# A change to a kernel

A Trainium2 kernel in Tile. Each change is traced through the code before it is run; then its result is given, and at the end why.

## The inputs

From the reference program:

~~~python
D_MODEL = 1024
BATCH = 1
SEQ = 256
DEPTH = 2
MEM_LEN = 256
HEAD_DIM = 64
LRU_WIDTH = 256
LRU_BLOCKS = 4
LRU_BLOCK = LRU_WIDTH // LRU_BLOCKS
CONV_WIDTH = 4
LRU_C = 8.0
FOX_HEADS = 8
FOX_WIDTH = FOX_HEADS * HEAD_DIM
RET_HEADS = 4
RET_WIDTH = RET_HEADS * HEAD_DIM
MIX_WIDTH = LRU_WIDTH + FOX_WIDTH + RET_WIDTH
SPLIT_SIZES = (LRU_WIDTH, LRU_WIDTH, FOX_WIDTH, FOX_WIDTH, FOX_WIDTH, FOX_HEADS, RET_WIDTH, RET_WIDTH, RET_WIDTH, RET_WIDTH)
IN_WIDTH = sum(SPLIT_SIZES)
CROSS_HEADS = 4
CROSS_HEAD_DIM = D_MODEL // CROSS_HEADS
D_FF = ((8 * D_MODEL + 3 * 256 - 1) // (3 * 256)) * 256
Q_BLOCK = 128
RET_CHUNK = 128
ROPE_THETA = 10000.0
EPS = 1e-6
kernel_name = 'hymba_style_lru_fox_retention_hybrid'
~~~

The reference program's inputs, by name, type and shape:

~~~text
x: float32 [1, 256, 1024]
mem: float32 [1, 256, 1024]
positions: int32 [1, 256]
pre_mix_g: float32 [2, 1024]
post_mix_g: float32 [2, 1024]
w_in: float32 [2, 1024, 3080]
conv_w: float32 [2, 4, 256]
conv_b: float32 [2, 256]
w_rg: float32 [2, 4, 64, 64]
b_rg: float32 [2, 256]
w_ig: float32 [2, 4, 64, 64]
b_ig: float32 [2, 256]
lru_lambda: float32 [2, 256]
fox_b_f: float32 [2, 8]
w_out: float32 [2, 1024, 1024]
pre_cross_g: float32 [2, 1024]
post_cross_g: float32 [2, 1024]
mem_norm_g: float32 [1024]
w_cq: float32 [2, 1024, 1024]
w_ck: float32 [2, 1024, 1024]
w_cv: float32 [2, 1024, 1024]
w_co: float32 [2, 1024, 1024]
pre_ffn_g: float32 [2, 1024]
post_ffn_g: float32 [2, 1024]
w_gate: float32 [2, 1024, 2816]
w_up: float32 [2, 1024, 2816]
w_down: float32 [2, 2816, 1024]
~~~

## The kernel

This version passes the check below. Parts that the changes do not touch are left out, as marked.

~~~python
import heapq
from contextlib import ExitStack
import ml_dtypes
import numpy as np
import concourse.bass as bass
import concourse.tile as tile
from concourse import mybir
from concourse._compat import with_exitstack
F32 = mybir.dt.float32
F32R = mybir.dt.float32r
BF16 = mybir.dt.bfloat16
I32 = mybir.dt.int32
AF = mybir.ActivationFunctionType
ALU = mybir.AluOpType
AX = mybir.AxisListType.X
P = 128
D = 1024
KC = D // P
SEQ = 256
NT = SEQ // P
DEPTH = 2
# ... lines 22 to 24 left out
NEG = -1e30
HD = 64
RAW_BUFS = 5
SPLIT_BUFS = 8
WORK_BUFS = 21
# ... lines 30 to 46 stand in the diff
G_MEM, G_CROSS, G_FFN = 16, 24, 40
L_CW, L_CB, L_BR, L_BI, L_LAM = 56, 72, 76, 80, 84
N_ROWS = 88
def _constants():
    i = np.arange(P)
    gamma = 1.0 - np.exp2(-5.0 - np.arange(4, dtype=np.float64))
    diff = np.arange(SEQ)[None, None, :] - i[:, None, None]
# ... lines 54 to 57 left out
    mask = np.concatenate([m, m, m, m, z, m, z, m, np.eye(P)], axis=1)
    f = [np.eye(P), i[:, None] <= i[None, :], np.ones((P, P)), dec.reshape(P, -1), inv]
    return [np.asarray(x, np.float32) for x in f], mask.astype(ml_dtypes.bfloat16)
def _pack(inp):
    (eye, tri, ones, dec, inv), mask = _constants()
    pack = np.zeros((P, C_END), np.float32)
    pack[:, C_ID:C_ID + P] = eye
    pack[:, C_TRI:C_TRI + P] = tri
    pack[:, C_ONE:C_ONE + P] = ones
    pack[:, C_DEC:C_INV] = dec
    pack[:, C_INV:C_BD] = inv
    pack[0:N_FIRST, C_R1:C_R1 + P] = inp["pre_mix_g"].reshape(-1, P)
    for r0, name in ((G_MEM, "mem_norm_g"), (G_CROSS, "pre_cross_g"), (G_FFN, "pre_ffn_g"), (L_CW, "conv_w"),
# ... lines 71 to 77 stand in the diff
        for h in range(2):
            bd[h, :, :, g, :, h, :] = w[:, :, h].transpose(2, 0, 1, 3)
    return pack, mask
def _pieces(total, bits):
    parts, rest = [], total
    for b in bits:
        q = np.floor(rest * 2.0 ** b) / 2.0 ** b
        parts.append(float(q))
        rest -= q
    parts.append(float(rest))
    return parts
def _span(ap):
    lo = ap.offset
    hi = lo + 1 + sum((n - 1) * abs(st) for st, n in list(ap.ap)[1:])
    return ap.tensor.name, lo, hi
def _size(ap):
    return int(np.prod(ap.shape[1:]))
class Flow:
    def __init__(self):
        self.clock = {"PE": 0.0, "ACT": 0.0, "DVE": 0.0, "POOL": 0.0, "DMA": 0.0}
        self.seq, self.tasks, self.pumps, self.written, self.hold = 0, [], [], {}, 0
        self.free = {}
    @property
    def now(self):
        return self.clock["PE"]
    def write(self, ap, t):
        name, lo, hi = _span(ap)
        old = [w for w in self.written.get(name, []) if not (lo <= w[0] and w[1] <= hi)]
        self.written[name] = old + [(lo, hi, t)]
    def ready(self, ap):
        name, lo, hi = _span(ap)
        return max((t for a, b, t in self.written.get(name, []) if a < hi and lo < b), default=0.0)
    def issue(self, engine, cost, outs, ins, latency=0.15):
        start = max([self.clock[engine]] + [self.ready(x) for x in ins] + [self.free.get(o.tensor.name, 0.0) for o in outs])
        if start > self.clock[engine] + 0.3 and self.clock[engine] > self.now - 1: print("STALL", engine, round(self.clock[engine],2), round(start - self.clock[engine],2), [getattr(o.tensor,"name","?") for o in outs], round(self.now,2))
        self.clock[engine] = start + cost
        for o in outs:
            self.write(o, start + cost + latency)
    def _push(self, gen, wait):
        if isinstance(wait, (int, float)):
            at = self.now + wait
        else:
            at = max(self.ready(x) for x in (wait if isinstance(wait, list) else [wait]))
        self.seq += 1
        heapq.heappush(self.tasks, (at, self.seq, gen))
    def spawn(self, gen, wait=0.0):
        self._push(gen, wait)
        self.run()
    def run(self):
        while self.tasks and self.tasks[0][0] <= self.now:
            _, _, gen = heapq.heappop(self.tasks)
            wait = next(gen, None)
            if wait is not None:
                self._push(gen, wait)
# ... lines 132 to 135 left out
    def need(self, cond):
        while not cond():
            assert self.tasks, "nothing left that could bring this about"
            self.clock["PE"] = max(self.now, self.tasks[0][0])
            self.tick()
TABLES = {AF.Tanh: 0, AF.Exp: 0, AF.Sin: 1, AF.Sqrt: 2}
class Engine:
    def __init__(self, eng, name, flow):
        self.eng, self.name, self.flow, self.table = eng, name, flow, AF.Tanh
    def __getattr__(self, op):
        fn = getattr(self.eng, op)
        def call(*args, **kw):
            aps = [x for x in list(args) + [v for k, v in kw.items() if k not in ("out", "accum_out")]
                   if hasattr(x, "tensor")]
            outs = [kw[k] for k in ("out", "accum_out") if k in kw]
            if "out" not in kw:
                outs.append(aps.pop(0))
# ... lines 153 to 161 stand in the diff
            fn(*args, **kw)
        return call
    def cost(self, op, outs, ins, kw):
        n = max(_size(x) for x in outs + ins[:1])
        if self.name == "ACT":
            f = ([x for x in kw["funcs"] if x in TABLES] or [self.table])[0]
            load, self.table = 1.3 * (TABLES.get(f) != TABLES.get(self.table)), f
            return load + 0.1 + n * 0.833e-3 + 0.09 * ("accum_out" in kw) + 0.09 * (len(ins) > 1)
        if self.name == "POOL":
# ... lines 171 to 174 left out
            return 0.15 + n * (0.9e-3 if kw.get("op1") is not None else 3.4e-3)
        if op == "reciprocal":
            return 0.06 + n * 6.3e-3
        psum = any(x.space == bass.MemoryType.PSUM for x in outs + ins)
        one = op in ("tensor_copy", "tensor_scalar", "memset") and not psum
        return 0.13 + n * (0.52e-3 if one else 1.04e-3)
class Block:
    def __init__(self, src, n, nk, per=None):
        self.src, self.n, self.nk = src.rearrange("(c p) n -> p c n", p=P), n, nk
# ... lines 184 to 186 left out
        self.parts, self.uses = {}, {}
# ... lines 188 to 191 left out
def decoder(ctx: ExitStack, tc: tile.TileContext, a, out):
    nc = tc.nc
    flow = Flow()
    V, S, PO = Engine(nc.vector, "DVE", flow), Engine(nc.scalar, "ACT", flow), Engine(nc.gpsimd, "POOL", flow)
    SY = Engine(nc.sync, "SP", flow)
    cp = ctx.enter_context(tc.tile_pool(name="const", bufs=1))
    wp = ctx.enter_context(tc.tile_pool(name="weights", bufs=1))
    kp = ctx.enter_context(tc.tile_pool(name="work", bufs=1))
# ... lines 200 to 206 left out
    def work(shape, dt=F32, n="w"):
        return kp.tile(shape, dt, tag="w", name=nm(n), bufs=WORK_BUFS)
# ... lines 209 to 212 left out
    def const(shape, dt=F32, n="c"):
        return cp.tile(shape, dt, tag=nm(n), name=nm(n))
    def matmul(out_ap, lhsT, rhs, start, stop):
        nc.tensor.matmul(out_ap, lhsT, rhs, start=start, stop=stop)
        passes = 4 if lhsT.dtype == F32 else 1
        flow.issue("PE", max(_size(out_ap) * passes, 256) / 2400.0 + 0.003, [out_ap], [lhsT, rhs])
# ... lines 219 to 224 left out
    def root(out_ap, x, t, y):
        V.tensor_scalar(t.bitcast(I32), x.bitcast(I32), 1, None, op0=ALU.logical_shift_right)
        V.tensor_scalar(y.bitcast(I32), t.bitcast(I32), -1, 0x5F3759DF, op0=ALU.mult, op1=ALU.add)
        s = 1.0
        for _ in range(3):
            V.tensor_tensor(t, y, y, op=ALU.mult)
            V.tensor_tensor(t, t, x, op=ALU.mult)
            V.scalar_tensor_tensor(y, t, -3.0 * s * s, y, op0=ALU.add, op1=ALU.mult)
            s = -2.0 * s * s * s
        V.scalar_tensor_tensor(out_ap, y, 1.0 / s, x, op0=ALU.mult, op1=ALU.mult)
    def softplus(out_ap, x, n):
        ab, e, d, w, w2, q = (small([P, n], n=k) for k in ("ab", "e", "d", "aw", "aw2", "aq"))
        V.scalar_tensor_tensor(ab, x, -1.0, x, op0=ALU.mult, op1=ALU.max)
        S.activation(e, ab, AF.Exp, bias=0.0, scale=-1.0)
        PO.tensor_scalar(d, e, 2.0, None, op0=ALU.add)
        yield d
        V.reciprocal(d, d)
        PO.tensor_tensor(w, e, d, op=ALU.mult)
        PO.tensor_tensor(w2, w, w, op=ALU.mult)
        PO.tensor_scalar(q, w2, 2.0 / 17.0, 2.0 / 15.0, op0=ALU.mult, op1=ALU.add)
        for k in range(6, -1, -1):
            PO.tensor_tensor(q, q, w2, op=ALU.mult)
            PO.tensor_scalar(q, q, 2.0 / (2 * k + 1), None, op0=ALU.add)
        PO.tensor_tensor(q, q, w, op=ALU.mult)
        PO.tensor_scalar(ab, x, 0.0, None, op0=ALU.max)
        PO.tensor_tensor(out_ap, ab, q, op=ALU.add)
    def pick(out_ap, ins):
        c, r = flow.clock, max(flow.ready(x) for x in ins)
# ... lines 253 to 261 stand in the diff
        matmul(ps_ap, xl, wh, False, last)
    def half(ap, c):
        return ap[:, SEQ * c:SEQ * c + SEQ]
    def halves(ap, n=2):
        return ap.rearrange("p (c i) -> p c i", c=n)
    def transposes(src_list):
        b = bank("tr")
# ... lines 269 to 273 left out
    plan, at = [], {"load": 0, "split": 0, "slots": 0, "use": 0}
    spare = []
    freed = {"raw": [0.0] * RAW_BUFS, "split": [0.0] * SPLIT_BUFS}
    def columns(w, c0, n, per=None):
        b = Block(w[:, c0:c0 + n], n, KC, per)
        plan.extend((b, i) for i in range(KC // b.per))
        return b
    def rowblock(w, r0, ks, side=False):
        bs = []
        for k in ks:
            b = Block(w[r0 + k * P:r0 + (k + 1) * P, :], D, 1)
            b.side = side
# ... lines 286 to 293 stand in the diff
            flow.free[rv.tensor.name] = freed["raw"].pop(0)
# ... lines 295 to 300 stand in the diff
        side = spare and b.side
        if at["slots"] == SPLIT_BUFS and not side:
            return
        c = flow.clock
        idle = max(c["ACT"], flow.ready(b.parts[i]) - 0.5) < c["PE"] + SLACK and c["DVE"] < c["PE"] + 2 * SLACK
        lead = at["split"] - at["use"] - 1
        here = flow.ready(b.parts[i]) < c["PE"] + SLACK
        if force or (idle and not flow.hold) or (here and lead < (LEAD if not flow.hold else HOLD_LEAD)):
            m = b.per * b.n
            if side:
                b.slot = spare.pop()
                hi, lo = (kp.tile([P, D], F32R, tag=f"mt{x}{b.slot}", name=nm(x), bufs=1) for x in "hl")
            else:
# ... lines 314 to 321 stand in the diff
            at["split"] += 1
    def weights(b, k, total, sl=None):
        i = b.piece(k)
        while not isinstance(b.parts.get(i), tuple):
            before = dict(at)
            pump(True)
            assert before != at, "the stream of weights is stuck"
        at["use"] = max(at["use"], b.index[i])
        c = b.uses[i] = b.uses.get(i, 0) + 1
        if c == total * b.per:
            if b.slot is None:
                at["slots"] -= 1
                freed["split"].append(flow.now + 0.6)
            else:
                spare.append(b.slot)
        o = (k % b.per) * b.n
        lo_, hi_ = (0, b.n) if sl is None else (sl.start, sl.stop)
        return tuple(x[:, o + lo_:o + hi_] for x in b.parts[i])
    def project(x, b):
        q = bank("acc")
        for k in range(KC):
            wh, wl = weights(b, k, NT)
            mm3(q[:, 0:b.n], x[0][:, k, :], x[1][:, k, :], wh, wl, k == 0, k == KC - 1)
            flow.tick()
        return q
    def project_t(x, b):
        q = bank("acc")
        for c in range(2):
            for k in range(KC):
                wh, wl = weights(b, k, 2, slice(P * c, P * c + P))
                mm3(halves(half(q, c)), wh, wl, x[0][:, :, k, :], x[1][:, :, k, :], k == 0, k == KC - 1)
                flow.tick()
        return q
    X = [const([P, D], n="x") for _ in range(NT)]
# ... lines 356 to 362 stand in the diff
    identb = maskb[:, 1024:1024 + P]
    minus_half = const([P, 4], n="mh")
# ... lines 365 to 374 stand in the diff
        while not nrm[1].done:
            yield 0.5
        PO.dma_start(out=posi, in_=a["positions"][0].rearrange("(t p) -> p t", p=P))
        PO.dma_start(out=cst[:, C_DEC:C_END], in_=a["pack"][:, C_DEC:C_END])
        for t in range(NT):
            PO.dma_start(out=msrc[t], in_=a["mem"][0, t * P:(t + 1) * P, :])
        state["loaded"] = True
    def rotary_tables():
        posf = small([P, NT])
        V.tensor_copy(posf, posi)
        ang, n1, n2, s, s2, m = (work([P, NT, 32], n="ang") for _ in range(6))
        inv = cst[:, C_INV:C_BD]
        for t in range(NT):
            PO.tensor_scalar(ang[:, t, :], inv, posf[:, t:t + 1], None, op0=ALU.mult)
# ... lines 389 to 391 left out
        t1, t2, t3, t4, t5, t6 = _pieces(big, (-8, 0, 8, 16, 24))
        d1, d2, d3 = _pieces(two_pi, (8, 19))
        def rint(dst, src, f):
            PO.tensor_scalar(dst, src, f, magic, op0=ALU.mult, op1=ALU.add)
            PO.tensor_scalar(dst, dst, -magic, None, op0=ALU.add)
        def less(dst, src, n, part):
            PO.tensor_scalar(m, n, -part, None, op0=ALU.mult)
# ... lines 399 to 410 stand in the diff
        V.scalar_tensor_tensor(s2, s, -1.0, s, op0=ALU.mult, op1=ALU.max)
        V.tensor_scalar(s2, s2, -1.0, float(np.pi / 2), op0=ALU.mult, op1=ALU.add)
        S.activation(sinb, s, AF.Sin, bias=0.0, scale=1.0)
        S.activation(cosb, s2, AF.Sin, bias=0.0, scale=1.0)
    def load_post(name, l):
        g = kp.tile([P, D], F32, tag="gpost", name=nm("gpost"), bufs=1)
        PO.dma_start(out=g, in_=a[name][l].partition_broadcast(P))
        return g
    def pair(key):
        return tuple(kp.tile([P, NT, KC, P], F32R, tag=key + x, name=nm(key + x), bufs=1) for x in "hl")
    def mixed():
        return [tuple(kp.tile([P, KC, P], F32R, tag=f"mt{x}{t}", name=nm("mt" + x), bufs=1) for x in "hl")
                for t in range(NT)]
    xt_all, mem_all = pair("xt"), pair("mem")
# ... lines 425 to 431 stand in the diff
        xg = work([P, 4, P], n="xg")
        gb = cols[:, g0 + 4 * half:g0 + 4 * half + 4].unsqueeze(2).to_broadcast([P, 4, P])
        V.tensor_tensor(xg, quads(b), gb, op=ALU.mult)
        S.copy(h, xg)
        return l, xg, h
    def rest(l, xg, h):
        V.tensor_tensor(l, xg, h, op=ALU.subtract)
    def start_norm(nrm, pr, t):
        nrm.x = tuple(x[:, t] for x in pr)
        nrm.rs = small([P, 1], n="rstd")
    def scale_norm(nrm, src):
        ss = small([P, 1], n="ss")
        junk = kp.tile([P, D], BF16, tag="junk", name=nm("junk"), bufs=1)
        S.activation(junk, src, AF.Square, bias=0.0, scale=D ** -0.5, accum_out=ss)
        PO.tensor_scalar(ss, ss, EPS, None, op0=ALU.add)
        rsqrt(nrm.rs, ss)
# ... lines 448 to 464 stand in the diff
        for c in range(2):
            junk = kp.tile([P, D], BF16, tag="junk", name=nm("junk"), bufs=1)
            S.activation(junk[:, 0:512], dn[c], AF.Square, bias=0.0, scale=D ** -0.5, accum_out=sq[:, c:c + 1])
        y = [work([P, 512], n="y") for c in range(2)]
        for c, sl in enumerate(cut):
            V.tensor_tensor(y[c], dn[c], g[:, sl], op=ALU.mult)
        V.scalar_tensor_tensor(ss, sq[:, 0:1], eps, sq[:, 1:2], op0=ALU.add, op1=ALU.add)
        rsqrt(rs, ss)
        if not last:
            start_norm(nrm, xt_all, t)
        flow.hold += t in HOLD
        yield POST_WAIT
        for c, sl in enumerate(cut):
            V.scalar_tensor_tensor(X[t][:, sl], y[c], rs, X[t][:, sl], op0=ALU.mult, op1=ALU.add)
            if last:
                SY.dma_start(out=out[0, t * P:(t + 1) * P, sl], in_=X[t][:, sl])
        todo = []
        for c, sl in enumerate(cut if not last else []):
            yield X[t][:, sl]
            todo.append(flip_half(nrm, X[t], g0, c))
        for r in todo:
            rest(*r)
        flow.hold -= t in HOLD
        if last:
            nrm.done = 1
            return
        scale_norm(nrm, X[t])
    def rows_product(lhs, blocks, ks, ready, spawn_post, ahead=2):
        dn = [[None] * 2 for _ in range(NT)]
        def step(t, ki, c):
# ... lines 495 to 497 left out
            flow.need(lambda: ready(t, k))
            sl = slice(512 * c, 512 * c + 512)
            wh, wl = weights(blocks[ki], 0, 2 * NT, sl)
            mm3(dn[t][c], lhs[t][0][:, k, :], lhs[t][1][:, k, :], wh, wl, ki == 0, ki == KC - 1)
# ... lines 502 to 504 left out
                for c in range(2):
                    step(t, ki, c)
        late = range(ahead, KC)
        for t in range(NT):
            for ki, c in ([(ki, c) for c in range(2) for ki in late] if t < NT - 1 else
# ... lines 510 to 516 stand in the diff
        lf, cum, kT, qT = [None] * NT, [None] * NT, [None] * NT, [None] * NT
        rs = [None] * NT
        def use_fv_hi(t, q):
            S.activation(v[t][:, 256:512], q[:, 0:256], AF.Copy, bias=0.0, scale=rs[t])
            z, lf[t], cum[t] = small([P, 8], n="z"), small([P, 8], n="lf"), small([P, 8], n="cum")
            V.scalar_tensor_tensor(z, q[:, 256:264], rs[t], bf[:, l, :], op0=ALU.mult, op1=ALU.add)
            V.tensor_scalar(z, z, -1.0, None, op0=ALU.mult)
            yield from softplus(lf[t], z, 8)
# ... lines 525 to 530 left out
        def use_fv_lo(t, q):
            S.activation(v[t][:, 0:256], q[:, 0:256], AF.Copy, bias=0.0, scale=rs[t])
            got["v", t] = 1
            return
            yield
        def augmented(t, q, scale, c_col, sign, dst):
            aug = work([P, 8, 66], n="aug")
            qv = q.rearrange("p (h d) -> p h d", h=8)
            if scale is None:
# ... lines 540 to 546 stand in the diff
            yield aug
            for g in range(2):
                b = transposes([aug[:, 4 * g + j, :] for j in range(4)])
                r = work([P, 4, P], n="augT")
                S.copy(r[0:66], quads(b[0:66, :]))
                dst.append(r)
        def use_fk(t, q):
            kT[t] = []
            yield from augmented(t, q, None, 64, 1.0, kT[t])
            got["k", t] = 1
        def use_fq(t, q):
            qT[t] = []
            yield from augmented(t, q, HD ** -0.5, 65, -1.0, qT[t])
            while not all((x, s) in got for x in "kv" for s in range(t + 1)):
                yield 0.3
            if t > 0:
                while ("fo", t - 1) not in got:
                    yield 0.3
            yield from fox(t)
        def fox(t):
# ... lines 567 to 570 left out
            state = []
            def logits(g, hs):
# ... lines 573 to 584 left out
                for i in range(nh):
                    S.activation(e[:, i * w1:(i + 1) * w1], b[:, i * w1:(i + 1) * w1], AF.Exp,
                                 bias=mx[:, h0 + i:h0 + i + 1], scale=1.0, accum_out=rsum[:, h0 + i:h0 + i + 1])
# ... lines 588 to 612 left out
            V.reciprocal(ri, rsum)
            o = work([P, 8, HD], n="fo")
# ... lines 615 to 620 left out
            split(mt[t][0][:, 2:6, :], mt[t][1][:, 2:6, :], quads(tb))
            for k in range(2, 6):
                got["mt", t, k] = 1
        lxp, lyT = [None], [None]
        def use_lru(t, q):
            s = work([P, 512], n="lxy")
# ... lines 627 to 633 stand in the diff
            S.copy(lyT[0][:, :, t * P:(t + 1) * P], tb[:, 2:4, :])
            if t == NT - 1:
                yield from lru()
        def lru():
            x, ly = lxp[0], lyT[0]
            xc, g = work([P, 2, SEQ], n="xc"), work([P, 2, SEQ], n="lg")
            tr, ti = work([P, 2, SEQ], n="lr"), work([P, 2, SEQ], n="li")
            S.activation(g, ly, AF.Square, bias=0.0, scale=1.0)
            for c in range(2):
# ... lines 643 to 646 left out
                V.tensor_scalar(xc[:, c, :], x[:, c, 3:3 + SEQ], cw(3), cols[:, ob:ob + 1], op0=ALU.mult, op1=ALU.add)
                for j in range(3):
                    V.scalar_tensor_tensor(xc[:, c, :], x[:, c, j:j + SEQ], cw(j), xc[:, c, :], op0=ALU.mult,
                                           op1=ALU.add)
                yield 1.0
            PO.tensor_scalar(g, g, 0.044715, 1.0, op0=ALU.mult, op1=ALU.add)
            PO.tensor_tensor(g, g, ly, op=ALU.mult)
            yield xc
            for gate, dst in ((0, tr), (1, ti)):
                b = bank("gate")
                for c in range(2):
                    matmul(b[:, c * SEQ:(c + 1) * SEQ], bd[:, l, gate, c, :], xc[:, c, :], True, True)
                for c in range(2):
                    o = 4 * gate + 2 * l + c
                    S.activation(dst[:, c, :], b[:, c * SEQ:(c + 1) * SEQ], AF.Tanh, bias=hb[:, o:o + 1], scale=0.5)
# ... lines 662 to 678 stand in the diff
            V.scalar_tensor_tensor(u, ti, 1.0, xc, op0=ALU.add, op1=ALU.mult)
            S.activation(t2, t2, AF.Sqrt, bias=0.0, scale=-1.0)
            PO.tensor_tensor(u, u, r, op=ALU.mult)
            PO.tensor_tensor(u, u, t2, op=ALU.mult)
            yield u
            h = t2
            for c in range(2):
                V.tensor_tensor_scan(h[:, c, :], av[:, c, :], u[:, c, :], 0.0, op0=ALU.mult, op1=ALU.add)
            V.scalar_tensor_tensor(g, g, 1.0, ly, op0=ALU.add, op1=ALU.mult)
            yield [g, h]
            V.scalar_tensor_tensor(h, h, 0.5, g, op0=ALU.mult, op1=ALU.mult)
            yield h
            for t in range(NT):
                split(mt[t][0][:, 0:2, :], mt[t][1][:, 0:2, :], h[:, :, t * P:(t + 1) * P])
                got["mt", t, 0] = got["mt", t, 1] = 1
        rT, rv, rw, sc = [None] * NT, [None] * NT, [None] * NT, {}
        def use_rqk(t, q):
            qv = q.rearrange("p (h d) -> p h d", h=8)
            x1, x2 = qv[:, :, 0:32], qv[:, :, 32:64]
            co = cosb[:, t, :].unsqueeze(1).to_broadcast([P, 8, 32])
            si = sinb[:, t, :].unsqueeze(1).to_broadcast([P, 8, 32])
            ab, rot = work([P, 2, 8, 32], n="rab"), work([P, 8, HD], n="rot")
            for lo, (f, g, op) in enumerate(((co, si, ALU.subtract), (si, co, ALU.add))):
                V.scalar_tensor_tensor(ab[:, 0], x1, rs[t], f, op0=ALU.mult, op1=ALU.mult)
                V.scalar_tensor_tensor(ab[:, 1], x2, rs[t], g, op0=ALU.mult, op1=ALU.mult)
                V.tensor_tensor(rot[:, :, 32 * lo:32 * lo + 32], ab[:, 0], ab[:, 1], op=op)
# ... lines 705 to 707 left out
            rT[t] = work([P, 4, P], n="rT")
            S.copy(rT[t], quads(tb))
            yield rT[t]
            for e in range(2):
# ... lines 712 to 717 left out
                s = work([P, 4, P], n="rsc")
# ... lines 719 to 726 left out
        def use_rvg(t, q):
# ... lines 728 to 734 left out
            while not (("sc", t) in got and all(("rv", s) in got for s in range(t + 1))):
# ... lines 736 to 743 left out
            V.tensor_reduce(mu, y, axis=AX, op=ALU.add)
            V.tensor_scalar(mu, mu, 1.0 / HD, None, op0=ALU.mult)
            yc, sq = work([P, 4, HD], n="yc"), work([P, 4, HD], n="ysq")
            V.tensor_tensor(yc, y, mu.unsqueeze(2).to_broadcast([P, 4, HD]), op=ALU.subtract)
            V.tensor_tensor(sq, yc, yc, op=ALU.mult)
            V.tensor_reduce(var, sq, axis=AX, op=ALU.add)
            V.tensor_scalar(var, var, 1.0 / HD, EPS, op0=ALU.mult, op1=ALU.add)
            rsqrt(rn, var)
            yield 0.0
            V.scalar_tensor_tensor(yc, rw[t].rearrange("p (h d) -> p h d", h=4), rh, yc, op0=ALU.mult, op1=ALU.mult)
            yield rn
            V.tensor_tensor(yc, yc, rn.unsqueeze(2).to_broadcast([P, 4, HD]), op=ALU.mult)
            yield yc
            yf = yc.rearrange("p h d -> p (h d)")
# ... lines 758 to 771 stand in the diff
        split(h, l, src)
        return h, l
    def memory_keys(blk, h):
        return parts(project_t(mem_all, blk["ck", h]), "mkT")
    def cross(xt, kt, blk):
        ot = mixed()
        got, v, et = {}, {}, {}
        def scores(h, q):
            qh, ql = parts(q, "cqT")
            yield [qh, ql] + list(kt[h])
            b = bank("clg")
            for t in range(NT):
                for c in range(2):
                    x = slice(SEQ * c + P * t, SEQ * c + P * t + P)
                    mm3(half(b, t), qh[:, x], ql[:, x], half(kt[h][0], c), half(kt[h][1], c), c == 0, c == 1)
            mx, rsum = small([P, 2], n="cmx"), small([P, 2], n="crs")
            V.tensor_reduce(mx, halves(b), axis=AX, op=ALU.max, negate=True)
            e = work([P, 512], n="ce")
            for t in range(NT):
                f = xt[t].by[1.0 / 16.0]
                V.tensor_tensor(mx[:, t:t + 1], mx[:, t:t + 1], f, op=ALU.mult)
                S.activation(half(e, t), half(b, t), AF.Exp, bias=mx[:, t:t + 1], scale=f, accum_out=rsum[:, t:t + 1])
# ... lines 794 to 830 left out
    def ffn(xt, blk, make_post):
        gt, got = {}, {}
        dn = [[None] * 2 for _ in range(NT)]
        def first():
# ... lines 835 to 860 left out
        def hidden(c):
# ... lines 862 to 864 left out
            V.tensor_tensor(halves(gs), halves(qg), got["rs"].unsqueeze(1).to_broadcast([P, 2, SEQ]), op=ALU.mult)
# ... lines 866 to 870 left out
            for t in range(NT):
                for k in range(2):
                    o = SEQ * k + P * t
                    gt[t, 4 + 2 * (c - 1) + k] = tuple(x[:, o:o + P] for x in (h, l))
        def step(t, k, cc):
# ... lines 876 to 878 left out
            wh, wl = weights(blk["down", k], 0, 2 * NT, slice(512 * cc, 512 * cc + 512))
            mm3(dn[t][cc], gt[t, k][0], gt[t, k][1], wh, wl, k == 0, k == FK - 1)
            flow.tick()
        first()
        spare.extend(range(NT))
        for c in range(1, FB):
            if c == FB - 1:
                spawn_post = make_post()
            hidden(c)
            for k in blk["down_at", c]:
# ... lines 889 to 891 left out
        late = blk["down_at", FB]
        for t in range(NT):
            for k, cc in ([(k, cc) for cc in range(2) for k in late] if t < NT - 1 else
                          [(k, cc) for k in late for cc in range(2)]):
# ... lines 896 to 927 stand in the diff
        transpose(tb[:, 0:N_ROWS - N_FIRST], rows2)
        V.tensor_copy(cols[:, N_FIRST:N_ROWS], tb[:, 0:N_ROWS - N_FIRST])
# ... lines 930 to 986 stand in the diff
        nrm = [Norm() for _ in range(NT)]
        rows_product(mt, b["out"], b["mix_ks"], ready, poster(g, nrm, G_CROSS + 8 * l))
        ot, ready = cross(nrm, kt, b)
        g = load_post("post_cross_g", l)
        nrm = [Norm() for _ in range(NT)]
        rows_product(ot, b["co"], list(range(KC)), ready, poster(g, nrm, G_FFN + 8 * l))
        nxt = [Norm() for _ in range(NT)]
        ffn(nrm, b, lambda: poster(load_post("post_ffn_g", l), nxt, G_MIX + 8 * (l + 1), last))
        nrm = nxt
    flow.need(lambda: all(n.done for n in nrm))
_INS = ["x", "mem", "positions", "post_mix_g", "w_in", "w_out", "post_cross_g", "w_cq", "w_ck", "w_cv", "w_co",
        "post_ffn_g", "w_gate", "w_up", "w_down"]
def kernel(**inputs):
    import concourse.bacc as bacc
    from concourse.bass_utils import run_bass_kernel_spmd
    nc = bacc.Bacc("TRN2", target_bir_lowering=False, num_devices=1)
    inputs = {n: np.asarray(v) for n, v in inputs.items()}
    data = {n: np.ascontiguousarray(inputs[n]) for n in _INS}
    data["pack"], data["mask"] = _pack(inputs)
# ... lines 1006 to 1014 left out
~~~

## The check

Each version is built for the chip and then run in the instruction-level simulator with its race detector on. The run must end, and the outputs must be finite and agree with the reference within bounds. A version can fail by a data race, a semaphore race, a deadlock, NaN or inf, wrong values, a read of memory that it has not written, or a refusal by the build. The simulator fills memory that was never written with NaN and refuses most reads of bytes that still belong to an earlier tile. Tile gives a tile its slot at its first write; tiles of one tag take their slots in the order in which the code first writes them, while other ready work may be reordered; a deadlock over slots is found when the kernel is built.

## Change 1, to the kernel above

~~~diff
--- before.py
+++ after.py
@@ -30,17 +30,18 @@
 PIECE = 1056
 SLACK = 1.6
 WARM = 7
+WARM2 = 4
 LEAD = 4
 LATE = 6
 HOLD = (0,)
 POST_WAIT = 0.0
-MEM_WAIT = 5.0
+MEM_AT = (35.0, 45.0)
 FK = DFF // P
 FB = 1 + (DFF - 512) // SEQ
 HOLD_LEAD = 1
 POOL_GAIN = 0.3
-C_ID, C_R1, C_FIRST = 0, 128, 256
-C_TRI, C_ONE, C_R2, C_BF, C_SOON = 256, 384, 512, 640, 656
+C_ID, C_R1, C_BF, C_FIRST = 0, 128, 256, 272
+C_TRI, C_ONE, C_R2, C_SOON = 272, 400, 528, 656
 C_DEC, C_INV, C_BD, C_END = 656, 1680, 1712, 2736
 G_MIX = 0
 N_FIRST = 16
@@ -71,7 +72,7 @@
                      (L_CB, "conv_b"), (L_BR, "b_rg"), (L_BI, "b_ig"), (L_LAM, "lru_lambda")):
         v = inp[name].reshape(-1, P)
         pack[r0 - N_FIRST:r0 - N_FIRST + v.shape[0], C_R2:C_R2 + P] = v
-    pack[:, C_BF:C_SOON] = inp["fox_b_f"].reshape(1, -1)
+    pack[:, C_BF:C_FIRST] = inp["fox_b_f"].reshape(1, -1)
     bd = pack[:, C_BD:C_END].reshape(2, 64, DEPTH, 2, 2, 2, 64)
     for g, name in enumerate(("w_rg", "w_ig")):
         w = inp[name].reshape(DEPTH, 2, 2, 64, 64)
@@ -153,9 +154,12 @@
             if "dma" in op:
                 fn(*args, **kw)
                 f = self.flow
-                t = max(f.clock["DMA"], f.now, f.free.get(outs[0].tensor.name, 0.0) + 1.5)
+                if self.name == "POOL":
+                    f.issue("POOL", 1.05, [], [])
+                t = max(f.clock["DMA"], max(f.now, f.clock.get(self.name, 0.0),
+                                            f.free.get(outs[0].tensor.name, 0.0)) + 1.1)
                 f.clock["DMA"] = t + outs[0].nbytes() / 370e3
-                f.write(outs[0], f.clock["DMA"] + 2.0)
+                f.write(outs[0], f.clock["DMA"] + 1.3)
                 return
             cost = self.cost(op, outs, aps, dict(kw, funcs=[x for x in args if isinstance(x, AF)]))
             self.flow.issue(self.name, cost, outs, aps)
@@ -253,9 +257,15 @@
         kw = {"op": ALU.add}
         end = {e: max(c[e.name], r) + e.cost("tensor_tensor", [out_ap], ins, kw) for e in (V, PO)}
         return PO if end[PO] + POOL_GAIN < end[V] else V
-    def split(hi, lo, src, any_engine=False):
+    def split(hi, lo, src, any_engine=False, later=None):
+        def low(eng=None):
+            eng = eng or (pick(lo, [src, hi]) if any_engine else V)
+            eng.tensor_tensor(lo, src, hi, op=ALU.subtract)
         S.copy(hi, src)
-        (pick(lo, [src, hi]) if any_engine else V).tensor_tensor(lo, src, hi, op=ALU.subtract)
+        if later is None:
+            low()
+        else:
+            later.append(low)
     def mm3(ps_ap, xh, xl, wh, wl, first, last):
         matmul(ps_ap, xh, wh, first, False)
         matmul(ps_ap, xh, wl, False, False)
@@ -286,8 +296,34 @@
             plan.append((b, 0))
             bs.append(b)
         return bs
-    def pump(force=False):
-        while at["load"] < len(plan) and at["load"] - at["split"] < RAW_BUFS:
+    blks = []
+    for l in range(DEPTH):
+        b = {}
+        for name, c0, n in (("fv_hi", 1792, 264), ("fk", 1024, 512), ("lru", 0, 512), ("fv_lo", 1536, 256),
+                            ("fq", 512, 512), ("rqk", 2056, 512), ("rvg", 2568, 512)):
+            b[name] = columns(a["w_in"][l], c0, n, 2 if not blks and not b else None)
+        for h in (0, 1):
+            b["ck", h] = columns(a["w_ck"][l], SEQ * h, SEQ)
+        b["mix_ks"] = [0, 1, 2, 3, 4, 5, 6, 7]
+        b["out"] = rowblock(a["w_out"][l], 0, b["mix_ks"])
+        b["cv", 0] = columns(a["w_cv"][l], 0, 512)
+        for n, h in (("cq", 0), ("cq", 1), ("ck", 2), ("ck", 3), ("cq", 2), ("cq", 3)):
+            b[n, h] = columns(a["w_" + n][l], SEQ * h, SEQ)
+        b["cv", 1] = columns(a["w_cv"][l], 512, 512)
+        b["co"] = rowblock(a["w_co"][l], 0, range(KC))
+        rows = list(range(FK))
+        for c in range(FB):
+            c0, n = (0, 512) if c == 0 else (512 + SEQ * (c - 1), SEQ)
+            b["gate", c], b["up", c] = (columns(a[w][l], c0, n) for w in ("w_gate", "w_up"))
+            if c > 0:
+                b["down_at", c] = [k for k in range(2 * c + 2) if k in rows and k < FK - LATE]
+                rows = [k for k in rows if k not in b["down_at", c]]
+                b.update(zip([("down", k) for k in b["down_at", c]], rowblock(a["w_down"][l], 0, b["down_at", c], True)))
+        b["down_at", FB] = rows
+        b.update(zip([("down", k) for k in rows], rowblock(a["w_down"][l], 0, rows, True)))
+        blks.append(b)
+    def load(n):
+        while at["load"] < len(plan) and at["load"] - at["split"] < n:
             b, i = plan[at["load"]]
             raw = wp.tile([P, PIECE], F32, tag="raw", name=nm("raw"), bufs=RAW_BUFS)
             rv = raw[:, 0:b.per * b.n]
@@ -295,6 +331,8 @@
             SY.dma_start(out=rv.rearrange("p (c n) -> p c n", c=b.per), in_=b.src[:, i * b.per:(i + 1) * b.per, :])
             b.parts[i] = rv
             at["load"] += 1
+    def pump(force=False, later=None):
+        load(RAW_BUFS)
         if at["split"] == at["load"]:
             return
         b, i = plan[at["split"]]
@@ -314,8 +352,8 @@
                 hi, lo = (wp.tile([P, PIECE], F32R, tag=x, name=nm(x), bufs=SPLIT_BUFS) for x in ("hi", "lo"))
                 at["slots"] += 1
                 flow.free[hi.tensor.name] = flow.free[lo.tensor.name] = freed["split"].pop(0)
-            split(hi[:, 0:m], lo[:, 0:m], b.parts[i], True)
-            freed["raw"].append(flow.ready(lo))
+            split(hi[:, 0:m], lo[:, 0:m], b.parts[i], True, later)
+            freed["raw"].append(flow.ready(lo) or flow.ready(hi) + 2.0)
             b.parts[i] = (hi, lo)
             b.index = getattr(b, "index", {})
             b.index[i] = at["split"]
@@ -356,7 +394,7 @@
     cst = const([P, C_END], n="cst")
     ident, tri, ones = (cst[:, c:c + P] for c in (C_ID, C_TRI, C_ONE))
     rows1, rows2 = cst[0:N_FIRST, C_R1:C_R1 + P], cst[0:N_ROWS - N_FIRST, C_R2:C_R2 + P]
-    bf = cst[:, C_BF:C_SOON].rearrange("p (l h) -> p l h", l=DEPTH)
+    bf = cst[:, C_BF:C_FIRST].rearrange("p (l h) -> p l h", l=DEPTH)
     dec = cst[:, C_DEC:C_INV].rearrange("p (q e d i) -> p e d q i", q=2, e=2, d=2)
     bd = cst[:, C_BD:C_END].rearrange("p (l g c j) -> p l g c j", l=DEPTH, g=2, c=2)
     maskb = const([P, 1024 + P], BF16, n="maskb")
@@ -365,10 +403,14 @@
     cols = const([P, N_ROWS], n="cols")
     posi = const([P, NT], I32, n="posi")
     cosb, sinb = const([P, NT, 32], n="cos"), const([P, NT, 32], n="sin")
-    sp2, hb = const([P, 4], n="sp2"), const([P, 8], n="hb")
+    spl, hb = const([P, 8], n="spl"), const([P, 8], n="hb")
+    sp2, sp4 = spl[:, 0:4], spl[:, 4:8]
     S.dma_start(out=cst[:, 0:C_FIRST], in_=a["pack"][:, 0:C_FIRST])
     for c in range(2):
         SY.dma_start(out=X[0][:, 512 * c:512 * c + 512], in_=a["x"][0, 0:P, 512 * c:512 * c + 512])
+    load(2)
+    SY.dma_start(out=X[1], in_=a["x"][0, P:2 * P, :])
+    load(RAW_BUFS)
     PO.memset(minus_half, -0.5)
     state = {"loaded": False}
     def late_loads():
@@ -399,12 +441,16 @@
             PO.tensor_tensor(dst, src, m, op=ALU.add)
         rint(n1, ang, 1.0 / big)
         less(s, ang, n1, t1)
+        yield s
         less(s, s, n1, t2)
         less(s, s, n1, t3)
+        yield s
         less(s2, s, n1, t4 + t5 + t6)
         rint(n2, s2, 1.0 / two_pi)
+        yield n2
         for n, part in ((n2, d1), (n1, t4), (n2, d2), (n1, t5), (n2, d3), (n1, t6)):
             less(s, s, n, part)
+            yield s
         lim = 3.1415925
         PO.tensor_scalar(s, s, lim, -lim, op0=ALU.min, op1=ALU.max)
         yield s
@@ -425,7 +471,7 @@
     msrc = [kp.tile([P, D], F32, tag=f"mtl{t}", name=nm("msrc"), bufs=1) for t in range(NT)]
     class Norm:
         def __init__(self):
-            self.rs, self.by, self.done = None, {}, 0
+            self.rs, self.by, self.done, self.scaled = None, {}, 0, False
     def flip_half(nrm, src, g0, half):
         h, l = (x[:, 4 * half:4 * half + 4, :] for x in nrm.x)
         b = transposes([src[:, (4 * half + j) * P:(4 * half + j + 1) * P] for j in range(4)])
@@ -448,17 +494,10 @@
         for f in (0.5, 1.0 / 16.0):
             nrm.by[f] = small([P, 1], n="f")
             PO.tensor_scalar(nrm.by[f], nrm.rs, f, None, op0=ALU.mult)
+        nrm.scaled = True
         nrm.eps = small([P, 1], n="eps")
         PO.tensor_scalar(nrm.eps, ss, 4.0 * EPS, None, op0=ALU.mult)
         nrm.done = 1
-    def transpose_norm(nrm, src, g0, pr, t, wait=0.0):
-        start_norm(nrm, pr, t)
-        for half in range(2):
-            r = flip_half(nrm, src, g0, half)
-            rest(*r)
-            if wait:
-                yield wait
-        scale_norm(nrm, src)
     def post(t, dn, g, nrm, g0, last=False, eps=EPS):
         sq, ss, rs = small([P, 2], n="sq"), small([P, 1], n="ssp"), small([P, 1], n="rp")
         cut = [slice(512 * c, 512 * c + 512) for c in range(2)]
@@ -510,7 +549,7 @@
                           [(ki, c) for ki in late for c in range(2)]):
                 step(t, ki, c)
             spawn_post(t, dn[t])
-    def mixer(l, xt, blk):
+    def mixer(l, xt, blk, skew):
         mt = mixed()
         got = {}
         v = [work([P, 512], n="fv") for _ in range(NT)]
@@ -540,7 +579,7 @@
                 V.tensor_scalar(aug[:, :, 0:64], qv, rs[t], None, op0=ALU.mult)
             else:
                 V.tensor_scalar(aug[:, :, 0:64], qv, rs[t], scale, op0=ALU.mult, op1=ALU.mult)
-            PO.memset(aug[:, :, (129 - c_col):(130 - c_col)], 1.0)
+            V.memset(aug[:, :, (129 - c_col):(130 - c_col)], 1.0)
             while ("cum", t) not in got:
                 yield 0.3
             V.tensor_scalar(aug[:, :, c_col:c_col + 1], cum[t].unsqueeze(2), sign, None, op0=ALU.mult)
@@ -627,7 +666,7 @@
             S.activation(s, q, AF.Copy, bias=0.0, scale=rs[t])
             if t == 0:
                 lxp[0], lyT[0] = work([P, 2, SEQ + 3], n="lxp"), work([P, 2, SEQ], n="lyT")
-                PO.memset(lxp[0][:, :, 0:3], 0.0)
+                V.memset(lxp[0][:, :, 0:3], 0.0)
             yield s
             tb = quads(transposes([s[:, j * P:(j + 1) * P] for j in range(4)]))
             S.copy(lxp[0][:, :, 3 + t * P:3 + (t + 1) * P], tb[:, 0:2, :])
@@ -662,17 +701,18 @@
                 yield 0.6
             yield [tr, ti]
             S.activation(g, g, AF.Tanh, bias=0.0, scale=float(np.sqrt(2.0 / np.pi)))
-            t2 = work([P, 2, SEQ], n="t2")
+            t2, r = work([P, 2, SEQ], n="t2"), work([P, 2, SEQ], n="rec")
             for c in range(2):
-                f = sp2[:, 2 * l + c:2 * l + c + 1]
+                f, f2 = (x[:, 2 * l + c:2 * l + c + 1] for x in (sp2, sp4))
                 S.activation(t2[:, c, :], tr[:, c, :], AF.Tanh, bias=f, scale=f)
-            yield t2
-            d, r = work([P, 2, SEQ], n="ld"), work([P, 2, SEQ], n="rec")
-            PO.tensor_scalar(d, t2, -1.0, 1.0, op0=ALU.mult, op1=ALU.add)
-            for c in range(2):
-                yield d
-                V.reciprocal(r[:, c, :], d[:, c, :])
-            yield r
+                S.activation(r[:, c, :], tr[:, c, :], AF.Exp, bias=f2, scale=f2)
+            yield [t2, r]
+            d = work([P, 2, SEQ], n="ld")
+            PO.tensor_scalar(d, t2, 1.0, -1.0, op0=ALU.mult, op1=ALU.add)
+            PO.tensor_scalar(r, r, 0.5, 0.5, op0=ALU.mult, op1=ALU.add)
+            PO.tensor_tensor(d, d, r, op=ALU.mult)
+            yield d
+            V.scalar_tensor_tensor(r, d, 2.0, r, op0=ALU.add, op1=ALU.mult)
             av = tr
             V.scalar_tensor_tensor(av, t2, 1.0, r, op0=ALU.add, op1=ALU.mult)
             u = ti
@@ -758,14 +798,19 @@
             tb = transposes([yf[:, j * P:(j + 1) * P] for j in range(2)])
             split(mt[t][0][:, 6:8, :], mt[t][1][:, 6:8, :], tb[:, 0:256].rearrange("p (c i) -> p c i", c=2))
             got["mt", t, 6] = got["mt", t, 7] = 1
-        for group in ([("fv_hi", use_fv_hi), ("fk", use_fk)], [("lru", use_lru)], [("fv_lo", use_fv_lo)],
-                      [("fq", use_fq)], [("rqk", use_rqk)], [("rvg", use_rvg)]):
+        def scaled(x, task):
+            while not x.scaled:
+                yield 0.3
+            yield from task
+        first = [("fv_hi", use_fv_hi), ("fk", use_fk)]
+        for group in ([first] if skew else [[x] for x in first]) + [
+                [("lru", use_lru)], [("fv_lo", use_fv_lo)], [("fq", use_fq)], [("rqk", use_rqk)], [("rvg", use_rvg)]]:
             for t in range(NT):
                 flow.need(lambda: xt[t].done)
                 rs[t] = xt[t].rs
                 for name, use in group:
                     q = project(xt[t].x, blk[name])
-                    flow.spawn(use(t, q))
+                    flow.spawn(scaled(xt[t], use(t, q)))
         return mt, lambda t, k: ("mt", t, k) in got
     def parts(src, n):
         h, l = work([P, 512], F32R, n=n + "h"), work([P, 512], F32R, n=n + "l")
@@ -896,32 +941,6 @@
                 step(t, k, cc)
             spawn_post(t, dn[t], xt[t])
         del spare[:]
-    blks = []
-    for l in range(DEPTH):
-        b = {}
-        for name, c0, n in (("fv_hi", 1792, 264), ("fk", 1024, 512), ("lru", 0, 512), ("fv_lo", 1536, 256),
-                            ("fq", 512, 512), ("rqk", 2056, 512), ("rvg", 2568, 512)):
-            b[name] = columns(a["w_in"][l], c0, n, 2 if not blks and not b else None)
-        for h in (0, 1):
-            b["ck", h] = columns(a["w_ck"][l], SEQ * h, SEQ)
-        b["mix_ks"] = [0, 1, 2, 3, 4, 5, 6, 7]
-        b["out"] = rowblock(a["w_out"][l], 0, b["mix_ks"])
-        b["cv", 0] = columns(a["w_cv"][l], 0, 512)
-        for n, h in (("cq", 0), ("cq", 1), ("ck", 2), ("ck", 3), ("cq", 2), ("cq", 3)):
-            b[n, h] = columns(a["w_" + n][l], SEQ * h, SEQ)
-        b["cv", 1] = columns(a["w_cv"][l], 512, 512)
-        b["co"] = rowblock(a["w_co"][l], 0, range(KC))
-        rows = list(range(FK))
-        for c in range(FB):
-            c0, n = (0, 512) if c == 0 else (512 + SEQ * (c - 1), SEQ)
-            b["gate", c], b["up", c] = (columns(a[w][l], c0, n) for w in ("w_gate", "w_up"))
-            if c > 0:
-                b["down_at", c] = [k for k in range(2 * c + 2) if k in rows and k < FK - LATE]
-                rows = [k for k in rows if k not in b["down_at", c]]
-                b.update(zip([("down", k) for k in b["down_at", c]], rowblock(a["w_down"][l], 0, b["down_at", c], True)))
-        b["down_at", FB] = rows
-        b.update(zip([("down", k) for k in rows], rowblock(a["w_down"][l], 0, rows, True)))
-        blks.append(b)
     mem = [Norm() for _ in range(NT)]
     def setup_rest():
         tb = bank("tr")
@@ -930,57 +949,82 @@
         neg = small([P, 4])
         V.tensor_scalar(neg, cols[:, L_LAM:L_LAM + 4], -1.0, None, op0=ALU.mult)
         yield from softplus(sp2, neg, 4)
+        PO.tensor_scalar(sp4, sp2, -4.0, None, op0=ALU.mult)
         PO.tensor_scalar(sp2, sp2, -2.0, None, op0=ALU.mult)
         V.tensor_scalar(hb, cols[:, L_BR:L_BR + 8], 0.5, None, op0=ALU.mult)
         while not state["loaded"]:
             yield 0.5
         yield [posi, cst[:, C_DEC:C_END]]
         yield from rotary_tables()
-        for m in range(NT):
-            yield MEM_WAIT
-            src = msrc[m]
-            start_norm(mem[m], mem_all, m)
-            scale_norm(mem[m], src)
-            yield mem[m].rs
-            S.activation(src, src, AF.Copy, bias=0.0, scale=mem[m].rs)
-            yield src
-            for c in range(2):
-                rest(*flip_half(mem[m], src, G_MEM, c))
-                yield 1.0
-            mem[m].done = 2
+    def memory_norm(m):
+        while not state["loaded"] or flow.now < MEM_AT[m]:
+            yield 0.5
+        src = msrc[m]
+        yield src
+        start_norm(mem[m], mem_all, m)
+        scale_norm(mem[m], src)
+        yield mem[m].rs
+        PO.tensor_scalar(src, src, mem[m].rs, 0.0, op0=ALU.mult, op1=ALU.add)
+        yield src
+        for c in range(2):
+            r = flip_half(mem[m], src, G_MEM, c)
+            yield r[-1]
+            rest(*r)
+            yield 0.5
+        mem[m].done = 2
     warm = kp.tile([P, 512], BF16, tag="junk", name=nm("warm"), bufs=1)
     V.memset(warm, 0.0)
     S.activation(small([P, 1], n="zero"), minus_half[:, 0:1], AF.Tanh, bias=0.0, scale=0.0)
     wb = bank("warm")
-    for i in range(WARM):
-        matmul(wb, warm[:, 0:P], warm, True, True)
+    def busy(n):
+        for i in range(n):
+            matmul(wb, warm[:, 0:P], warm, True, True)
+    busy(WARM)
     tb = bank("tr")
     transpose(tb[:, 0:N_FIRST], rows1)
     V.tensor_copy(cols[:, 0:N_FIRST], tb[:, 0:N_FIRST])
     flow.pumps.append(pump)
     nrm = [Norm() for _ in range(NT)]
     start_norm(nrm[0], xt_all, 0)
-    todo = [flip_half(nrm[0], X[0], G_MIX, 0)]
-    pump(True)
-    todo.append(flip_half(nrm[0], X[0], G_MIX, 1))
-    for h in todo:
-        rest(*h)
-    for i in range(4):
-        pump(True)
-    S.dma_start(out=X[1], in_=a["x"][0, P:2 * P, :])
-    PO.dma_start(out=cst[:, C_FIRST:C_SOON], in_=a["pack"][:, C_FIRST:C_SOON])
-    PO.dma_start(out=maskb, in_=a["mask"])
-    scale_norm(nrm[0], X[0])
-    flow.spawn(late_loads())
-    flow.spawn(transpose_norm(nrm[1], X[1], G_MIX, xt_all, 1, wait=1.0), X[1])
-    flow.spawn(setup_rest(), rows2)
+    first, lows = flip_half(nrm[0], X[0], G_MIX, 0), []
+    pump(True, lows)
+    second = flip_half(nrm[0], X[0], G_MIX, 1)
+    busy(WARM2)
+    rest(*first)
+    lows[0](V)
+    rest(*second)
+    for eng in (PO, V, PO):
+        pump(True, lows)
+        lows[-1](eng)
+    nrm[0].done = 1
+    def second_tile():
+        start_norm(nrm[1], xt_all, 1)
+        flow.hold += 1
+        todo = []
+        for c in range(2):
+            todo.append(flip_half(nrm[1], X[1], G_MIX, c))
+            yield 0.3
+        for r in todo:
+            rest(*r)
+        flow.hold -= 1
+        for t in range(NT):
+            for _ in range(t + 1):
+                pump(True)
+            scale_norm(nrm[t], X[t])
+        PO.dma_start(out=cst[:, C_FIRST:C_SOON], in_=a["pack"][:, C_FIRST:C_SOON])
+        PO.dma_start(out=maskb, in_=a["mask"])
+        flow.spawn(late_loads())
+        flow.spawn(setup_rest(), rows2)
+        for m in range(NT):
+            flow.spawn(memory_norm(m), 1.0)
+    flow.spawn(second_tile(), X[1])
     for l in range(DEPTH):
         b = blks[l]
         last = l == DEPTH - 1
         def poster(g, nxt, g0, last=False):
             return lambda t, dn, x=None: flow.spawn(
                 post(t, dn, g, nxt[t], g0, last, x.eps if x else EPS))
-        mt, ready = mixer(l, nrm, b)
+        mt, ready = mixer(l, nrm, b, l > 0)
         g = load_post("post_mix_g", l)
         flow.need(lambda: all(m.done == 2 for m in mem))
         kt = [memory_keys(b, h) for h in (0, 1)]
~~~

### Trace

1. Hunks in order.
- Constants: `C_BF` moves to 256..272, `C_TRI` 272, `C_ONE` 400, `C_R2` 528; `MEM_AT`, `WARM2` are new.
- DMA cost model.
- `split`/`pump` gain `later`, which defers the write of `lo`.
- `blks` is built earlier; `load(n)` is split out of `pump` (tag `raw`, 5 slots).
- `sp2`, `sp4` become halves of `spl`; `X[1]` and the raw loads are issued early on SY.
- `rotary_tables` gains yields; `Norm.scaled` is added.
- `mixer` gets `skew` and `scaled`; two memsets move to V.
- LRU: `r` comes from Exp plus one Newton step.
- `memory_norm` and `second_tile` replace `transpose_norm` and the end of `setup_rest`.

2. Pack layout. `C_BF:C_FIRST` is 16 columns = DEPTH × 8. Then tri 272..400, ones 400..528, rows2 528..656 = `C_SOON` = `C_DEC`. The first DMA carries 0:272: ident, rows1 and bf. The second carries 272:656 and the third 656:2736. No range overlaps and none is missed.

3. Cost model. `f.clock.get(self.name, 0.0)` covers "SP", which is not a key. `f.issue("POOL", 1.05, [], [])` takes a max over one element. These lines change emission order only.

4. Stream. `load(2)` then `load(RAW_BUFS)` pop five zeros from `freed["raw"]`; each later pop follows an append by a split, because load − split is below 5 at each pop. `b.per` is 2 for the first block, so `fv_hi` has 4 pieces of 528 columns, below 1056. `blks` uses `columns` and `rowblock`, both defined above it, and the plan order is the same.

5. Can a deferred `lo` be read before it is written? `pump(True, lows)` copies `hi` of piece 0 and appends `low`; `lows[0](V)` follows. Each of the three further forced pumps is followed by `lows[-1](eng)`: PO, V, PO. Slots go 1 to 4 of 8 and loaded pieces exist, so each forced pump appends. `low` closes over its own call's `hi`, `lo`, `src`. If a pump inside a tick splits a piece in between, `later` is None and its `lo` is written at once. The first `weights` call comes after all of this. The fallback `flow.ready(lo) or flow.ready(hi) + 2.0` covers the unwritten `lo`. The sixth raw load is traced only after `lows[0]`, so the slot comes free. Closed.

6. Start of tile 0. `flip_half` writes `xg`, `h` for both halves; `rest(*first)` and `rest(*second)` write `l`. `nrm[0].done = 1` comes after both, so `project` reads written operands. `nrm[0].rs` is written only in `second_tile`; every consumer runs through `scaled`, which polls `x.scaled`, set after rsqrt and `by`. `busy(WARM2)` reads `warm`, tag `junk`; the next `junk` write is in `scale_norm`, traced later. `wb` is written again by the same engine with the same operands, and nothing reads it.

7. Are tri, ones and maskb read before their DMA is traced? `use_fv_hi` for tile 0 passes `scaled` only once `scale_norm(nrm[0])` has run. `second_tile` does not yield after that, and the calls up to the two `PO.dma_start` lines show no scheduler entry. So both DMAs are traced before any user resumes. The tile-1 projection waits in `flow.need(lambda: xt[t].done)`, which needs the same uninterrupted step. Closed by the missing yield.

8. `hb`, `sp2`, `sp4` and conv columns before `lru`? They are written by `setup_rest`, spawned on rows2. After `second_tile` (about 7 to 8 us in the model) PE still does `fv_hi` tile 1 (2.7 us), `fk` twice (10.4) and `lru` twice (10.4): about 23 us. rows2 follows two Pool DMA issues at most and a DMA backlog of up to five pieces of about 1.5 us. Softplus yields once. The writes are traced some 10 us ahead of `lru`. `sp4` is computed from `sp2` before `sp2` is scaled by −2, so it is −4·softplus.

9. `cosb`/`sinb` before `use_rqk`? The new yields stretch the tables. Each `less` is two Pool ops on 64 elements, at about 0.37 us for the multiply; ten of them plus rounding come to roughly 10 to 15 us. A start near 20 to 25 us gives an end near 40. The first `rqk` projection ends after a further `fv_lo` (5.2), `fq` (10.4) and `rqk` (5.2), past 50 us. No visible line guards it; only the margin of about 10 us holds it. Open as a risk.

10. Memory norm. Tile m starts at 35 or 45 us and after `state["loaded"]`. `cols[:, 16:24]` comes from `setup_rest`, long traced. `PO.tensor_scalar(src, src, rs, 0.0)` is SBUF to SBUF with a [P,1] pointer, so GpSimd is legal. `msrc` shares tag `mtl{t}` with `mt[t][1]`: `msrc` is written first by DMA, and the `mt` write waits until the transposes of `src` finish. The multiply that reads their bank needs an `xg` slot of tag `w`. The 21 slots would have to be held by chains that cannot end; rotary's six tiles end without new tiles, and `lru` holds about the same number as before (`t2`, `r`, then `d`). No cycle is found.

11. LRU algebra. log a = −4·sp·(1+tr); t2 = tanh(log a / 2); Exp gives a; 1/(1−t2) = (1+a)/2 = 0.5a + 0.5. `d` = (t2−1)·r, then (d+2)·r is Newton's step for 1/(1−t2). The Trainium skill's ScalarE page gives Exp an error of up to a few hundred ULP; squaring it leaves fp32 rounding. `r` and `t2` are both waited for, and `tr` becomes `av` only after both reads.

12. V memsets act on SBUF fp32 before the other columns of the same tiles are written. With `skew` false, `fv_hi` tile 1 releases its four slots before `fk` ends; with `skew` true, 2 + 4 pieces fit in 8. `spl` is 16 bytes a partition wider than the old `sp2`.

13. Weighing: every deferred write is traced ahead of its reader, and the algebra holds. The riskiest new access is tri through `use_fv_hi`, closed by `scaled` together with the unbroken tail of `second_tile`. What remains is the unguarded timing of the rotary tables and slot pressure on tag `w`. The forecast is that the version passes.

Verdict before the run: it passes the check (chance of passing: 77 in 100).

### Result

The version read memory that it had not written, or went out of bounds.

~~~text
RuntimeError: Attempt to read data for sbuf tensor cos16_79 (id: 13) accessed memory that's uninitialized
~~~

## Trying a fix

Step 9 found this fault and left it open: the message's cos16_79 is `cosb`, which `use_rqk` reads before `rotary_tables` has traced its write. Steps 8 and 10 rely on similar unguarded margins for what `setup_rest` writes, so the repair orders those readers too.

~~~diff
--- before.py
+++ after.py
@@ -413,5 +413,5 @@
     load(RAW_BUFS)
     PO.memset(minus_half, -0.5)
-    state = {"loaded": False}
+    state = {"loaded": False, "cols": False, "tables": False}
     def late_loads():
         while not nrm[1].done:
@@ -806,4 +806,6 @@
         for group in ([first] if skew else [[x] for x in first]) + [
                 [("lru", use_lru)], [("fv_lo", use_fv_lo)], [("fq", use_fq)], [("rqk", use_rqk)], [("rvg", use_rvg)]]:
+            for flag, name in (("cols", "lru"), ("tables", "rqk")):
+                flow.need(lambda: state[flag] or group[0][0] != name)
             for t in range(NT):
                 flow.need(lambda: xt[t].done)
@@ -953,10 +955,12 @@
         PO.tensor_scalar(sp2, sp2, -2.0, None, op0=ALU.mult)
         V.tensor_scalar(hb, cols[:, L_BR:L_BR + 8], 0.5, None, op0=ALU.mult)
+        state["cols"] = True
         while not state["loaded"]:
             yield 0.5
         yield [posi, cst[:, C_DEC:C_END]]
         yield from rotary_tables()
+        state["tables"] = True
     def memory_norm(m):
-        while not state["loaded"] or flow.now < MEM_AT[m]:
+        while not (state["loaded"] and state["cols"]) or flow.now < MEM_AT[m]:
             yield 0.5
         src = msrc[m]
~~~

`flow.need` runs queued tasks until the tables or the columns are traced, before the projection takes its PSUM bank, so every reader follows its writer. `setup_rest` stays queued and waits only for loads and its own tiles, so the wait ends. The new risk is a changed emission order: other chains may be traced earlier relative to `rqk` and press on the 21 slots of tag `w`. No cycle shows in the printed lines, so a pass is likely. Chance of passing: 83 in 100.

The patched version passed the check.

The run confirms that ordering the readers cures the fault; the patched version was not run on a chip. The `cols` flag in `mixer` and in `memory_norm` was tried only together with the `tables` one, so it is not proven needed. `flow.need` also holds back the tracing of the `rqk` projection, which a wait inside `use_rqk` would not. It avoids holding a PSUM bank meanwhile. That `flow.need` runs the queued tasks rests on `tick`, whose body is among the left-out lines; the pass bears it out.

## Why change 1 failed

Tile's dependencies follow the order in which accesses are traced. A read traced first gets no wait on a later write; the write waits for the read instead. `sinb` was untraced as well, since its activation stands directly before that of `cosb` with no yield between them.

A chip (not run) would be harmed: the instruction order itself puts the read first, so the rotation would use leftover SBUF bytes.

Before change 1 no printed guard existed either. Its pass shows that the tables were traced first in that run; the earlier spawn, the nine fewer yields and a model that charged Pool nothing for a DMA issue are the likely reasons.

The trace in hindsight. Step 9 found the place, "No visible line guards it; only the margin of about 10 us holds it", and left it open. Step 13 then declared "every deferred write is traced ahead of its reader", which step 9 had not shown for the tables; the same step still listed their "unguarded timing" as what remains, and forecast a pass all the same. It also named the read of `tri` the riskiest new access, although that one had been closed and the read of the tables had not.

The rqk side of the sum recounts to about 52 us from the trace's own start of 7 to 8 us, with the projections alone counted. The table side, "an end near 40", was a guess. It put no figure on softplus's chain of Pool operations or on the 1.05 us that the new model charges to Pool for each of six DMA issues (two in `second_tile`, four in `late_loads`). It also ignored other Pool work sharing that clock, such as the memory norms from 35 us. Part of the Pool cost is left out, so the margin could not be established. The absence of a guard could.

Step 8 also closes `hb`, `sp2` and `sp4` on an estimated margin. The patched version replaces that margin with the `cols` flag; no run shows that the margin had failed. Step 10 does the same for `cols[:, 16:24]`, which it calls "long traced": before change 1 the memory norms stood inside `setup_rest`, after that write, and the change took this order away.

Step 3 says that the new cost model changes "emission order only". It can also change the engine of a split's subtraction, since `pick` chooses between `PO` and `V` by the same clocks. The fault did not come from that choice.

Step 12 is wrong on one detail: in `augmented` the `V.memset` comes after the write of `aug[:, :, 0:64]`, not before the other columns. The columns are disjoint, so nothing follows from it.

To carry over. When a change adds yields to a task that writes shared tables, or spawns it later, look for a condition that keeps every reader from being traced before the write. A margin in the emission-time cost model is no such condition.
